# A change to a kernel

A Trainium2 kernel in Tile. Each change is traced through the code before it is run; then its result is given, and at the end why.

## The inputs

From the reference program:

~~~python
D_MODEL = 2048
BATCH = 1
SEQ = 256
DEPTH = 1
DEC_BATCH = 8
DEC_SEQ = 4
PAST_LEN = 256
PAGE_SIZE = 128
D_RNN = D_MODEL // 2
RNN_BLOCKS = 8
RNN_BLK = D_RNN // RNN_BLOCKS
RNN_CONV = 4
LRU_C = 8.0
HEAD_DIM = 128
D_ATT = D_MODEL // 2
N_HEADS = D_ATT // HEAD_DIM
N_KV = 2
HPG = N_HEADS // N_KV
KV_W = 2 * N_KV * HEAD_DIM
CMP_BLOCK = 32
CMP_STRIDE = 16
SLC_BLOCK = 64
TOPK = 8
WINDOW = 512
WIN_Q_BLOCK = 128
D_FF = 3 * D_MODEL
FFN_CONV = 3
D_IN = 2 * D_RNN + D_ATT + 3 * KV_W + 3 * N_HEADS + 2 * D_MODEL
RMS_EPS = 1e-6
NEG = -1e30
FORCE = 1e9
kernel_name = 'hawk_nsa_convffn_step'
~~~

The reference program's inputs, by name, type and shape:

~~~text
x_prompt: float32 [1, 256, 2048]
x_sample: float32 [8, 4, 2048]
cache_kv_cmp: float32 [1, 20, 128, 2, 2, 128]
cache_kv_slc: float32 [1, 20, 128, 2, 2, 128]
cache_kv_win: float32 [1, 8, 256, 2, 2, 128]
state_rnn_h: float32 [1, 8, 1024]
state_rnn_conv: float32 [1, 8, 3, 1024]
state_ffn_conv: float32 [1, 8, 2, 6144]
page_table: int32 [8, 2]
norm_mix: float32 [1, 2048]
w_in: float32 [1, 2048, 8728]
rnn_conv_w: float32 [1, 4, 1024]
rnn_conv_b: float32 [1, 1024]
rnn_wa: float32 [1, 8, 128, 128]
rnn_ba: float32 [1, 1024]
rnn_wx: float32 [1, 8, 128, 128]
rnn_bx: float32 [1, 1024]
rnn_lambda: float32 [1, 1024]
cmp_w: float32 [1, 2, 32, 128, 128]
cmp_pos: float32 [1, 2, 32, 128]
w_proj_rnn: float32 [1, 1024, 2048]
w_proj_att: float32 [1, 1024, 2048]
w_out: float32 [1, 2048, 2048]
norm_ffn: float32 [1, 2048]
ffn_w_gate: float32 [1, 2048, 6144]
ffn_w_up: float32 [1, 2048, 6144]
ffn_conv_w: float32 [1, 3, 6144]
ffn_conv_b: float32 [1, 6144]
ffn_w_down: float32 [1, 6144, 2048]
norm_final: float32 [2048]
~~~

## The kernel

This version passes the check below. Parts that the changes do not touch are left out, as marked.

~~~python
import math
from contextlib import ExitStack
import numpy as np
import concourse.bass as bass
import concourse.tile as tile
from concourse import mybir
from concourse._compat import with_exitstack
F32 = mybir.dt.float32
F32R = mybir.dt.float32r
BF16 = mybir.dt.bfloat16
I32 = mybir.dt.int32
AF = mybir.ActivationFunctionType
ALU = mybir.AluOpType
AX = mybir.AxisListType
PSUM = bass.MemoryType.PSUM
P = 128
D = 2048
NP = 256
NB = 8
TS = 4
NS = NB * TS
N = NP + NS
KD = D // P
DR = 1024
RB = DR // P
NH = 8
NG = 2
HPG = NH // NG
DFF = 6144
FB = DFF // P
NPOOL = 20
EPS = 1e-6
BIG = 1e30
SC = 1.0 / math.sqrt(P)
RW = 3 + NP + NB * (3 + TS)
RC = RW - 3
FW = 2 + NP + NB * (2 + TS)
FC = FW - 2
RS = 320
SLOPE = [2.0 ** -(h + 1) for h in range(NH)]
V_GM, V_GF, V_GL = 0, 16, 32
V_CW, V_CB, V_BA, V_BX, V_LAM = 48, 80, 88, 96, 104
V_FW, V_FB = 112, 256
V_N = 304
C_ID, C_NDP, C_NDC, C_CM, C_SL = 0, 128, 512, 544, 576
C_NDS, C_NDSC, C_SLR, C_REP, C_MP, C_RM = 584, 872, 1000, 1002, 1130, 1134
C_N = 1142
def constants():
    c = np.zeros((P, C_N), np.float32)
    t = np.arange(P)
    c[:, C_ID:C_ID + P] = np.eye(P)
    for o, t0, n in ((0, 0, 128), (128, 128, 256)):
        d = (t[:, None] + t0) - np.arange(n)[None, :]
        c[:, C_NDP + o:C_NDP + o + n] = np.where(d >= 0, -d, -BIG)
    for tb in range(2):
        n = np.arange(16)
        d = (t[:, None] + tb * 128) - (16 * n + 31)[None, :]
        ok = (d >= 0) & (n < 15)[None, :]
        c[:, C_NDC + 16 * tb:C_NDC + 16 * tb + 16] = np.where(ok, -d, -BIG)
        c[:, C_CM + 16 * tb:C_CM + 16 * tb + 16] = ok
    c[:, C_SL:C_SL + 8] = np.array(SLOPE)[None, :]
    b, p, s = t // 16, (t // 4) % 4, t % 4
    c[:, C_NDS:C_NDS + 256] = -(256 + s[:, None] - np.arange(256)[None, :])
    kb, ks = np.arange(NS) // TS, np.arange(NS) % TS
    ok = (b[:, None] == kb[None, :]) & (ks[None, :] <= s[:, None])
    c[:, C_NDS + 256:C_NDS + 288] = np.where(ok, -(s[:, None] - ks[None, :]), -BIG)
    kb, kn = t // 16, t % 16
    ok = (b[:, None] == kb[None, :]) & (kn < 15)[None, :]
    c[:, C_NDSC:C_NDSC + 128] = np.where(ok, -(256 + s[:, None] - (16 * kn + 31)[None, :]), -BIG)
    for g in range(NG):
        c[:, C_SLR + g] = np.array(SLOPE)[g * HPG + p]
    c[b * TS + s, C_REP + t] = 1.0
    c[t, C_MP + p] = 1.0
    c[t, C_RM + t // 16] = 1.0
    return c
@with_exitstack
def body(ctx, tc, a, o):
    nc = tc.nc
    V, S, G, T = nc.vector, nc.scalar, nc.gpsimd, nc.tensor
    ctx.enter_context(tc.manual_schedule())
    cst = ctx.enter_context(tc.tile_pool(name="cst", bufs=1))
    wt = ctx.enter_context(tc.tile_pool(name="wt", bufs=3))
    hp = ctx.enter_context(tc.tile_pool(name="hp", bufs=1))
    tmp = ctx.enter_context(tc.tile_pool(name="tmp", bufs=2))
    ps = ctx.enter_context(tc.tile_pool(name="ps", bufs=2, space=PSUM))
    def bank(tag, bufs):
        return lambda: ps.tile([P, 512], F32, tag=tag, name="ps_" + tag, bufs=bufs)
    psg, pss, pst, pso, psb = bank("g", 2), bank("s", 2), bank("t", 1), bank("o", 1), bank("b", 2)
    def pool(name, side="left", bufs=1):
        cm = tc.tile_pool(name=name, bufs=bufs, side=side, reuse_waits="tile")
        return cm, cm.__enter__()
    def close(cm):
        cm.__exit__(None, None, None)
    def w_tiles(src, shape=(8, P)):
        raw = wt.tile([P, *shape], F32, tag="raw", name="raw", bufs=4)
        if src is not None:
            nc.sync.dma_start(raw, src)
        return raw
    def w_parts(raw):
        shape = list(raw.shape)
        wh = wt.tile(shape, F32R, tag="wh", name="wh", bufs=3)
        wl = wt.tile(shape, F32R, tag="wl", name="wl", bufs=3)
        return wh, wl
    srcs = [a[w][j, i] for w, js in (("wxr", range(RB)), ("wgr", range(RB)), ("wq", range(NH)), ("wks", range(4)),
                                     ("wkw", range(2))) for j in js for i in range(2)]
    srcs += [a["wcm"][0, lh, k] for lh in range(2) for k in range(2)]
    srcs += [a["wkw"][j, i] for j in (2, 3) for i in range(2)] + [a["wgn"]]
    GN = len(srcs) - 1
    srcs += [a["wcm"][1, lh, k] for lh in range(2) for k in range(2)]
    for w, v in (("wga", "wpr"), ("wgb", "wpa")):
        for j in range(KD):
            srcs += [a[w][j, 0], a[w][j, 1], a[v][j]]
    srcs += [a["wo"][j, i] for j in range(KD) for i in range(2)]
    for hf in range(2):
        for f in range(hf * FB // 2, (hf + 1) * FB // 2):
            srcs += [a["wg"][f, 0], a["wg"][f, 1], a["wu"][f, 0], a["wu"][f, 1]]
        srcs += [a["wd"][hf, j, i] for j in range(KD) for i in range(3)]
    raws, ready, at_ = [], [], [0]
    def load_w():
        i = at_[0]
        at_[0] += 1
        while len(ready) < min(i + 3, len(srcs)):
            while len(raws) < min(len(ready) + 4, len(srcs)):
                src = srcs[len(raws)]
                raws.append(w_tiles(src, src.shape[1:]))
            n = len(ready)
            if n == GN:
                w = wt.tile([P, KD, 64], F32R, tag="wh", name="wg2", bufs=3)
                V.memset(w[:, :, 24:32].bitcast(F32), 0.0)
                ready.append((w[:, :, 0:24], w[:, :, 32:56], w))
            else:
                ready.append(w_parts(raws[n]))
            split(*ready[n][:2], raws[n])
        return ready[i]
    def split(hi, lo, src, eng=V):
        S.activation(hi, src, AF.Copy)
        eng.tensor_sub(lo, src, hi.bitcast(F32))
    def split3(part, src):
        rest = ap.tile([P, 512], F32, tag="rest", name="rest", bufs=2)
        shape = part(0).shape
        r = rest[:, :int(np.prod(shape[1:]))]
        if len(shape) == 3:
            r = r.rearrange("p (a b) -> p a b", b=shape[2])
        elif len(shape) == 4:
            r = r.rearrange("p (a b c) -> p a b c", b=shape[2], c=shape[3])
        S.activation(part(0), src, AF.Copy)
        yield r
        S.activation(part(1), r, AF.Copy)
        V.tensor_sub(part(2), r, part(1))
    def mm3(out, wh, wl, xh, xl, first, last):
        T.matmul(out, wh, xh, start=first, stop=False)
        T.matmul(out, wh, xl, start=False, stop=False)
        T.matmul(out, wl, xh, start=False, stop=last)
    def unit(out, n, xh, xl):
        for i in range(n):
            wh, wl = load_w()
            for k in range(8):
                kk = 8 * i + k
                mm3(out, wh[:, k], wl[:, k], xh[:, kk], xl[:, kk], kk == 0, kk == 8 * n - 1)
            if i < n - 1:
                yield
    late = []
    def run(gens, side=None):
        n = 0
        for g in gens:
            old, late[:] = late[:], []
            for _ in g:
                for f in old:
                    f()
                old, late[:] = late[:], []
                for f in (side or {}).get(n, ()):
                    f()
                n += 1
            late[:] = old + late
    vec = cst.tile([P, V_N], F32, name="vec")
    cs = cst.tile([P, C_N], F32, name="cs")
    ones = cst.tile([P, P], F32, name="ones")
    V.memset(ones, 1.0)
    mhalf = cst.tile([P, 4], F32, name="mhalf")
    V.memset(mhalf, -0.5)
    warm = tmp.tile([P, 4], F32, tag="rt", name="warm", bufs=1)
    ident = cs[:, C_ID:C_ID + P]
    def vcol(c, j):
        return vec[:, c + j:c + j + 1]
    def rows(pool, k, name, off, tag=None):
        t = pool.tile([P, k, RS], F32R, tag=tag or name, name=name)
        return t[:, :, off:off + N]
    hh = rows(hp, KD, "hh", 0)
    gap = hp.tile([P, 48], F32, tag="gap", name="gap")
    hl = rows(hp, KD, "hl", 8)
    def norm_in(x, gcol, hi, lo):
        S.activation(hi, x, AF.Copy, scale=gcol)
        V.scalar_tensor_tensor(lo, x, gcol, hi.bitcast(F32), op0=ALU.mult, op1=ALU.subtract)
    def squares(acc, x, first):
        if first:
            G.tensor_mul(acc[:, :N], x, x)
        else:
            sq = tmp.tile([P, N], F32, tag="sx", name="sq", bufs=2)
            G.tensor_mul(sq, x, x)
            G.tensor_add(acc[:, :N], acc[:, :N], sq)
    def new_acc():
        acc = tmp.tile([P, 384], F32, tag="cv", name="acc")
        V.memset(acc[:, N:], 0.0)
        return acc
    def rms_sum(q, acc, first, last):
        for tb in range(3):
            T.matmul(q[:, tb:tb + 1], acc[:, tb * P:(tb + 1) * P], ones[:, 0:1], start=first and tb == 0, stop=last,
                     skip_group_check=True)
    def rms_root(q):
        ms = tmp.tile([P, 4], F32, tag="ms", name="ms", bufs=1)
        V.tensor_scalar(ms[:, :3], q[:, :3], 1.0 / D, EPS, op0=ALU.mult, op1=ALU.add)
        rt = tmp.tile([P, 4], F32, tag="rt", name="rt", bufs=1)
        G.tensor_tensor(rt[:, :3], ms[:, :3], mhalf[:, :3], op=ALU.pow)
        return rt
    def rms_bcast(rt):
        q = pss()
        for tb in range(3):
            n = min(P, N - tb * P)
            T.matmul(q[:, tb * P:tb * P + n], rt[:, tb:tb + 1].to_broadcast([P, P]), ident[:, :n], start=True, stop=True)
        return q
    def rms_rows(q):
        rb = tmp.tile([P, N], F32, tag="rb", name="rb", bufs=1)
        S.activation(rb, q[:, :N], AF.Copy)
        return rb
    def wake(q, n):
        for _ in range(n):
            T.matmul(q[:, :P], ones, ones, start=True, stop=True)
    zcm, zp = pool("zp")
    q_sb = zp.tile([P, NH, N], F32, name="q_sb")
    xcm, xp = pool("xp", side="right")
    acc = new_acc()
    acc2 = q_sb[:, 0:2]
# ... lines 233 to 235 left out
    def x_load(c):
        xc = xp.tile([P, 2, N], F32, tag="xc", name="xc", bufs=3)
        raw = w_tiles(None)
        for k0, k1 in ((0, 1), (1, 2)) if c < 2 else ((0, 2),):
            nc.sync.dma_start(xc[:, k0:k1], a["x"][:, 2 * c + k0:2 * c + k1])
            (nc.sync if c + k0 else nc.scalar).dma_start(raw[:, 4 * k0:4 * k1], a["wkc"][c][:, 4 * k0:4 * k1])
        if c == 5:
            nc.sync.dma_start(vec[:, KD:], a["vec"][:, KD:])
            nc.sync.dma_start(cs, a["cst"])
        return xc, raw
    def x_squares(c, xc):
        i = 0 if c == 0 else 2 + 2 * (c % 2)
        sq = q_sb[:, i:i + 2]
        S.activation(sq, xc, AF.Square)
        return sq
    prev = None
    for c in range(8):
        xc, raw = x_load(c)
        if c == 0:
            S.activation(warm, mhalf, AF.Copy)
        wh, wl = w_parts(raw)
        for k2 in range(2):
            k = 2 * c + k2
            if c == 0:
                w4 = slice(4 * k2, 4 * k2 + 4)
                V.tensor_copy(wh[:, w4], raw[:, w4])
                norm_in(xc[:, k2], vcol(V_GM, k), hh[:, k], hl[:, k])
                V.tensor_sub(wl[:, w4], raw[:, w4], wh[:, w4].bitcast(F32))
                continue
            norm_in(xc[:, k2], vcol(V_GM, k), hh[:, k], hl[:, k])
            if c == 1:
                w4 = slice(4 * k2, 4 * k2 + 4)
                split(wh[:, w4], wl[:, w4], raw[:, w4])
            elif k2 == 0:
                split(wh, wl, raw)
        if prev is not None and c > 1:
            V.tensor_add(acc2, acc2, prev)
        prev = x_squares(c, xc)
        for k2 in range(2):
            k = 2 * c + k2
            if c == 0:
                for n, (w, x) in enumerate(((wh, hh), (wh, hl), (wl, hh))):
                    for j in range(4):
                        T.matmul(kz[j][:, :N], w[:, 4 * k2 + j], x[:, k], start=k == 0 and n == 0, stop=False)
            else:
                for j in range(4):
                    mm3(kz[j][:, :N], wh[:, 4 * k2 + j], wl[:, 4 * k2 + j], hh[:, k], hl[:, k], False, k == KD - 1)
    close(xcm)
    ycm, yp = pool("yp")
    kcm, kp = pool("kp", side="right")
    kv = [(yp if i else kp).tile([P, 4, N], F32, name=f"kv{i}") for i in range(3)]
    gt = yp.tile([56, N], F32, name="gt")
    kc = [yp.tile([P, NG, 9, 16], F32, name=f"kc{c}") for c in range(2)]
    yh = yp.tile([P, RB, N], F32R, name="yh")
    yl = yp.tile([P, RB, N], F32R, name="yl")
    rcm, rp = pool("rp", side="right")
    xr = rp.tile([P, RB, RW], F32, name="xr")
    gr = rp.tile([P, RB, N], F32, name="gr")
    st = rp.tile([P, RB, NB, 3], F32, name="st")
    h0 = rp.tile([P, RB, NB], F32, name="h0")
    A = rp.tile([P, RB, RW], F32, name="A")
    B = rp.tile([P, RB, RW], F32, name="B")
    C = rp.tile([P, RB, RW], F32, name="C")
    orn = rp.tile([P, RB, 36], F32, name="orn")
    nc.sync.dma_start(st, a["rcs"])
    nc.sync.dma_start(h0, a["rh0"])
    rb = None
    def samp(t):
        return t[:, :, 3 + NP:].rearrange("p k (b t) -> p k b t", t=3 + TS)
    def ptok(t):
        return t.rearrange("p (b t) -> p b t", t=TS)
# ... lines 307 to 310 left out
    def xr_out(j, q):
        V.tensor_mul(xr[:, j, 3:3 + NP], q[:, :NP], rb[:, :NP])
        V.tensor_mul(xs[:, j, :, 3:], ptok(q[:, NP:N]), ptok(rb[:, NP:]))
    qx = [psg(), psg()]
    lam = vec[:, V_LAM:V_LAM + 8]
    lt = [rp.tile([P, 8], F32, name=f"lt{i}") for i in range(6)]
    sp4 = rp.tile([P, 8], F32, name="sp4")
    mone = rp.tile([P, 1], F32, name="mone")
    V.memset(mone, -1.0)
    def r_lam0():
        V.tensor_scalar(lt[0], lam, -1.0, None, op0=ALU.mult)
        V.tensor_tensor(lt[1], lam, lt[0], op=ALU.min)
        S.activation(lt[2], lt[1], AF.Exp)
    def r_lam1():
        V.tensor_scalar(lt[3], lt[2], 2.0, None, op0=ALU.add)
        V.reciprocal(lt[3], lt[3])
        V.tensor_mul(lt[3], lt[3], lt[2])
        V.tensor_mul(lt[4], lt[3], lt[3])
        V.tensor_scalar(lt[5], lt[4], 1.0 / 19.0, None, op0=ALU.mult)
        for n in (17, 15, 13, 11, 9, 7, 5, 3):
            V.scalar_tensor_tensor(lt[5], lt[5], 1.0 / n, lt[4], op0=ALU.add, op1=ALU.mult)
        V.scalar_tensor_tensor(lt[5], lt[5], 1.0, lt[3], op0=ALU.add, op1=ALU.mult)
        V.tensor_scalar(lt[0], lt[0], 0.0, 4.0, op0=ALU.max, op1=ALU.mult)
        V.scalar_tensor_tensor(sp4, lt[5], 8.0, lt[0], op0=ALU.mult, op1=ALU.add)
# ... lines 335 to 355 left out
    pt_i = cst.tile([1, 2 * NB], I32, name="pt_i")
    nc.sync.dma_start(pt_i, a["pt"])
    pages = []
    def page(i):
        return bass.ds(pages[i], 1)
    def unit_xr(j):
        q = psg()
        yield from unit(q[:, :N], 2, hh, hl)
        xr_out(j, q)
        yield
    def unit_gr(j):
        q = psg()
        yield from unit(q[:, :N], 2, hh, hl)
        V.tensor_mul(gr[:, j], q[:, :N], rb)
        yield
    def unit_q(j):
        q = psg()
        yield from unit(q[:, :N], 2, hh, hl)
        V.scalar_tensor_tensor(q_sb[:, j], q[:, :N], SC / SLOPE[j], rb, op0=ALU.mult, op1=ALU.mult)
        yield
    def unit_kv(br, j):
        q = psg()
        yield from unit(q[:, :N], 2, hh, hl)
        V.tensor_mul(kv[br][:, j], q[:, :N], rb)
        if j == 3:
            nc.gpsimd.dma_start(o[f"kv{br}"], kv[br])
        yield
    cvs = {}
    def r_conv0(j):
        cv = tmp.tile([P, RC], F32, tag="cv", name="cv")
        S.activation(cv, xr[:, j, 3:3 + RC], AF.Identity, scale=vcol(V_CW + 24, j), bias=vcol(V_CB, j))
        wab = rp.tile([P, 2, P], F32, tag="wab", name="wab", bufs=2)
        nc.gpsimd.dma_start(wab, a["wab"][j])
        cvs[j] = cv, wab
    def r_conv1(j):
        cv = cvs[j][0]
        for w in range(3):
            V.scalar_tensor_tensor(cv, xr[:, j, w:w + RC], vcol(V_CW + 8 * w, j), cv, op0=ALU.mult, op1=ALU.add)
    def r_parts(j):
        cv, wab = cvs[j]
        cvp = [rp.tile([P, RC], F32R, tag=f"cv{i}", name=f"cv{i}", bufs=2) for i in range(2)]
        wp = [rp.tile([P, 2, P], F32R, tag=f"wab{i}", name=f"wab{i}", bufs=2) for i in range(2)]
        split(*cvp, cv, G)
        split(*wp, wab, G)
        cvs[j] = cv, wp, cvp
    def r_gate0(j):
        cv, wp, cvp = cvs[j]
        q = pss(), pss()
        for i in range(2):
            mm3(q[i][:, :RC], wp[0][:, i], wp[1][:, i], *cvp, True, True)
        cvs[j] = cv, *q
    def r_gate1(j):
        cv, pr, pi = cvs[j]
        S.activation(A[:, j, :RC], pr[:, :RC], AF.Sigmoid, bias=vcol(V_BA, j))
        S.activation(C[:, j, :RC], pi[:, :RC], AF.Sigmoid, bias=vcol(V_BX, j))
        S.activation(A[:, j, :RC], A[:, j, :RC], AF.Tanh, scale=sp4[:, j:j + 1])
        G.tensor_mul(C[:, j, :RC], C[:, j, :RC], cv)
        G.tensor_scalar(B[:, j, :RC], A[:, j, :RC], 1.0, None, op0=ALU.add)
    def r_gate2(j):
        V.reciprocal(B[:, j, :RC], B[:, j, :RC])
    def r_gate3(j):
        S.activation(B[:, j, :RC], B[:, j, :RC], AF.Identity, scale=2.0, bias=mone)
    def r_sqrt(j):
        S.activation(A[:, j:j + 2, :RC], A[:, j:j + 2, :RC], AF.Sqrt)
    def r_gelu(j):
        S.activation(gr[:, j:j + 2], gr[:, j:j + 2], AF.Gelu_apprx_tanh)
    def r_scan0(j):
        V.scalar_tensor_tensor(A[:, j, :RC], B[:, j, :RC], 1.0, A[:, j, :RC], op0=ALU.add, op1=ALU.mult)
        V.tensor_mul(A[:, j, :RC], A[:, j, :RC], C[:, j, :RC])
    def r_scan1(j):
        V.tensor_tensor_scan(C[:, j, :NP], B[:, j, :NP], A[:, j, :NP], 0.0, op0=ALU.mult, op1=ALU.add)
    def r_samples():
        for t in range(TS):
            pv = h0 if t == 0 else samp(C)[:, :, :, t - 1]
            V.tensor_mul(samp(C)[:, :, :, t], samp(B)[:, :, :, t], pv)
            V.tensor_add(samp(C)[:, :, :, t], samp(C)[:, :, :, t], samp(A)[:, :, :, t])
        G.tensor_copy(orn[:, :, 0:1], C[:, :, NP - 1:NP])
        G.tensor_copy(orn[:, :, 1:9], samp(C)[:, :, :, TS - 1])
        G.tensor_copy(orn[:, :, 9:12], xr[:, :, NP:NP + 3])
        for j in range(RB):
            G.tensor_copy(orn[:, j, 12:36].rearrange("p (b t) -> p b t", t=3), xs[:, j, :, TS:TS + 3])
        nc.gpsimd.dma_start(o["rnn"], orn)
    def r_out0(j):
        y = gr[:, j]
        V.tensor_mul(y[:, :NP], C[:, j, :NP], y[:, :NP])
        V.tensor_mul(ptok(y[:, NP:]), samp(C)[:, j, :, 0:TS], ptok(y[:, NP:]))
    def r_out1(j):
        split(yh[:, j], yl[:, j], gr[:, j])
    side = {}
    def at(n, f, *args):
        side.setdefault(n, []).append(lambda: f(*args))
    for j in range(RB):
        for i, f in ((0, r_conv0), (1, r_conv1), (2, r_parts), (3, r_gate0), (4, r_gate1), (6, r_gate2), (7, r_gate3)):
# ... lines 449 to 457 left out
    at(37, r_samples)
    run([unit_xr(j) for j in range(2, RB)] + [unit_gr(j) for j in range(RB)] + [unit_q(j) for j in range(NH)], side)
    close(rcm)
    ccm, cp = pool("cp", side="right")
    zero = cp.tile([P, 2], F32R, name="zero")
    V.memset(zero.bitcast(F32), 0.0)
    pos = cp.tile([P, 2, 32], F32, name="pos")
    nc.gpsimd.dma_start(pos, a["pos"])
    def cmp_load(c, b):
        if not pages:
            pages.extend(nc.sync.value_load(pt_i[0:1, i:i + 1], min_val=0, max_val=NPOOL - 1) for i in range(2 * NB))
        sg = cp.tile([P, 2, 16, 16], F32, tag="sg", name="sg", bufs=8)
        for pg in range(2):
            nc.sync.dma_start(sg[:, pg], a["cmp"][page(2 * b + pg), c].rearrange("o p l n -> (o p) l n"))
        sgs[c, b] = sg
    sgs, chs = {}, {}
    def cmp_rows(t, b):
        return t[:, :, 2:290].rearrange("p l (a x s) -> p a l x s", a=2, s=9)[:, :, :, :, b]
    def cmp_prompt(t, g):
        return t[:, :, 2:290].rearrange("p l (n g s) -> p l n g s", g=2, s=9)[:, :, :, g, 8]
    def cmp_tiles(c, lh):
        ch = cp.tile([P, 8, 292], F32R, tag="ch", name="ch", bufs=2)
        cl = cp.tile([P, 8, 292], F32R, tag="cl", name="cl", bufs=2)
        l0 = 8 * lh
        for g in range(NG):
            split(cmp_prompt(ch, g), cmp_prompt(cl, g),
                  kv[0][:, c * 2 + g, :NP].rearrange("p (n l) -> p l n", l=16)[:, l0:l0 + 8, :])
        for k in range(2):
            for g in range(2):
                split(ch[:, :, 290 * k + g], cl[:, :, 290 * k + g], pos[:, c, 16 * k + l0:16 * k + l0 + 8])
        chs[c, lh] = ch, cl
    def cmp_split(c, lh, b):
        (ch, cl), sg = chs[c, lh], sgs[c, b]
        split(cmp_rows(ch, b), cmp_rows(cl, b), sg[:, :, 8 * lh:8 * lh + 8, :])
# ... lines 492 to 507 left out
    def cmp_out(c, pc):
        pb = tmp.tile([P, 2], F32, tag="pb", name="pb")
        V.tensor_copy(pb, pc[:, 0:2])
        V.tensor_add(pb, pc[:, 272:274], pb)
        for g in range(NG):
            V.tensor_scalar(kc[c][:, g, :, 0:15], pc[:, 2:272].rearrange("p (n g s) -> p s n g", s=9, g=2)[:, :, :, g],
                            pb[:, 0:1], None, op0=ALU.add)
    def unit_gn():
        w = load_w()[2]
        q = psg()
        for k in range(KD):
            T.matmul(q[:56, :N], w[:, k, 0:56], hh[:, k], start=k == 0, stop=False)
            T.matmul(q[:56, :N], w[:, k, 0:56], hl[:, k], start=False, stop=k == KD - 1)
        V.tensor_mul(gt, q[:56, :N], rb[:56])
        yield
    V.memset(kc[0], 0.0)
    V.memset(kc[1], 0.0)
    side = {}
    at(0, cmp_tiles, 0, 0)
    at(1, cmp_tiles, 0, 1)
# ... lines 528 to 537 left out
    run([unit_kv(1, j) for j in range(4)] + [unit_kv(2, 0), unit_kv(2, 1), unit_cmp(0), unit_kv(2, 2), unit_kv(2, 3),
                                             unit_gn(), unit_cmp(1)], side)
    close(ccm)
    close(kcm)
    mcm, mp = pool("mp", side="right")
    mA = mp.tile([P, KD, N], F32, name="mA")
    acm, ap = pool("ap")
    def unit_gate(w, j):
        q = psg()
        yield from unit(q[:, :N], 2, hh, hl)
        th = tmp.tile([P, N], F32, tag="th", name="th")
        V.tensor_mul(th, q[:, :N], rb)
        S.activation(th, th, AF.Tanh, scale=0.5)
        return th
    def part_a(j):
        th = yield from unit_gate(a["wga"], j)
        yield
        q = psg()
        yield from unit(q[:, :N], 1, yh, yl)
        V.scalar_tensor_tensor(mA[:, j], th, 1.0, q[:, :N], op0=ALU.add, op1=ALU.mult)
        yield
    gts = ap.tile([P, 3, 24], F32, name="gts")
    gs = ap.tile([P, 6], F32, name="gs")
    def p_gates():
        gq = pst()
        V.memset(gts, 0.0)
        for tb in range(3):
            n = min(P, N - tb * P)
            T.transpose(gq[:n, tb * 64:tb * 64 + 56], gt[:, tb * P:tb * P + n], ident[:56, :56])
        for tb in range(3):
            n = min(P, N - tb * P)
            S.activation(gts[:n, tb], gq[:n, tb * 64:tb * 64 + 24], AF.Copy)
            V.tensor_add(gts[:n, tb], gq[:n, tb * 64 + 32:tb * 64 + 56], gts[:n, tb])
        S.activation(gts, gts, AF.Tanh, scale=0.5)
        V.tensor_scalar(gts, gts, 0.5, 0.5, op0=ALU.mult, op1=ALU.add)
    def p_rows():
        gq = pst()
        T.matmul(gq[:, :24], cs[:NS, C_REP:C_REP + P], gts[:NS, 2], start=True, stop=True)
        so = tmp.tile([P, NB, 16], F32, tag="sx", name="so", bufs=2)
        gsr = so.rearrange("p a b -> p (a b)")[:, :24].rearrange("p (x h) -> p x h", h=HPG)
        V.tensor_mul(gsr, gq[:, :24].rearrange("p (x h) -> p x h", h=HPG),
                     cs[:, C_MP:C_MP + HPG].unsqueeze(1).to_broadcast([P, 6, HPG]))
        V.tensor_reduce(gs, gsr, axis=AX.X, op=ALU.add)
    qs = ap.tile([P, NG, NB, 16], F32, name="qs")
    qr = ap.tile([P, NG, NB, 3, 16], BF16, name="qr")
    def p_queries():
        for g in range(NG):
            V.tensor_copy(qs[:, g].rearrange("p b (h t) -> p b h t", t=TS),
                          q_sb[:, g * HPG:(g + 1) * HPG, NP:].rearrange("p h (b t) -> p b h t", t=TS))
    def p_queries3():
        for g in range(NG):
            for r in split3(lambda x: qr[:, g, :, x], qs[:, g]):
                V.tensor_sub(r, qs[:, g], qr[:, g, :, 0])
    vn = ap.tile([P, 2, NG, 2, P], F32, name="vn")
    vs = ap.tile([NS, 2, NG, P], F32, name="vs")
    def p_values(br, g):
        q = psb()
        for tb in range(2):
            T.transpose(q[:, tb * P:(tb + 1) * P], kv[br][:, 2 + g, tb * P:(tb + 1) * P], ident)
        T.transpose(q[:NS, 256:384], kv[br][:, 2 + g, NP:], ident)
        S.activation(vn[:, br - 1, g], q[:, :256].rearrange("p (b e) -> p b e", b=2), AF.Copy)
        S.activation(vs[:, br - 1, g], q[:NS, 256:384], AF.Copy)
    vcs = ap.tile([P, NG, P], F32, name="vcs")
    vcp = ap.tile([P, NH, P], F32, name="vcp")
    def p_cmp_copy():
        vr = pct[:, :P].rearrange("p (h n) -> p h n", n=16)
        for h in range(NH):
            G.tensor_copy(vr[:, h], kc[1][:, h // HPG, 8])
    def p_cmp_values():
        vr = pct[:, :P].rearrange("p (h n) -> p h n", n=16)
        q = pss()
        for g in range(NG):
            T.transpose(q[:, P + g * P:2 * P + g * P], kc[1][:, g, 0:8].rearrange("p b n -> p (b n)"), ident)
        T.transpose(q[:, 0:P], vr.rearrange("p h n -> p (h n)"), ident)
        rest = ap.tile([P, 512], F32, tag="rest", name="vc", bufs=2)
        S.activation(rest[:, :P], q[:, :P], AF.Copy)
        G.tensor_mul(vcp, rest[:, :P].unsqueeze(1).to_broadcast([P, NH, P]),
                     cs[:, C_RM:C_RM + NH].unsqueeze(2).to_broadcast([P, NH, P]))
        S.activation(vcs, q[:, P:3 * P].rearrange("p (g e) -> p g e", g=2), AF.Copy)
    pcs = ap.tile([P, 2, NH, 16], F32, name="pcs")
    t16 = ap.tile([P, 2, NH], F32, name="t16")
    pct = ap.tile([P, NP], F32, name="pct")
    def p_cmp_score(h0):
        if h0 == 0:
            sx["pc"] = pss()
        for h in range(h0, h0 + 2):
            for tb in range(2):
                T.matmul(sx["pc"][:, tb * 128 + h * 16:tb * 128 + h * 16 + 16], q_sb[:, h, tb * P:(tb + 1) * P],
                         kc[0][:, h // HPG, 8], start=True, stop=True)
    def p_cmp_soft():
        q = sx["pc"]
        for tb in range(2):
            V.tensor_add(pcs[:, tb], q[:, tb * 128:tb * 128 + 128].rearrange("p (h n) -> p h n", n=16),
                         cs[:, C_NDC + 16 * tb:C_NDC + 16 * tb + 16].unsqueeze(1).to_broadcast([P, NH, 16]))
        V.tensor_reduce(t16, pcs, axis=AX.X, op=ALU.max)
        for tb in range(2):
            G.tensor_sub(pcs[:, tb], pcs[:, tb], t16[:, tb].unsqueeze(2).to_broadcast([P, NH, 16]))
            G.tensor_mul(pcs[:, tb], pcs[:, tb], cs[:, C_SL:C_SL + 8].unsqueeze(2).to_broadcast([P, NH, 16]))
    def p_cmp_exp():
        S.activation(pcs, pcs, AF.Exp)
    def p_cmp_mask():
        def rows(tb):
            return cs[:, C_CM + 16 * tb:C_CM + 16 * tb + 16].unsqueeze(1).to_broadcast([P, NH, 16])
        for tb in range(2):
            G.tensor_mul(pcs[:, tb], pcs[:, tb], rows(tb))
    def p_cmp_norm():
        V.tensor_reduce(t16, pcs, axis=AX.X, op=ALU.add)
        V.tensor_scalar(t16, t16, 1e-30, None, op0=ALU.max)
        V.reciprocal(t16, t16)
        V.tensor_mul(t16, t16, gts[:, 0:2, 0:8])
        for tb in range(2):
            G.tensor_mul(pcs[:, tb], pcs[:, tb], t16[:, tb].unsqueeze(2).to_broadcast([P, NH, 16]))
    def p_cmp_turn():
        q = pss()
        for tb in range(2):
            T.transpose(q[:, tb * P:(tb + 1) * P], pcs[:, tb].rearrange("p h n -> p (h n)"), ident)
        S.activation(pct, q[:, :NP], AF.Copy)
    def soft0(key, sp, segs, nd, scale, gates):
        pr = ap.tile([P, 384], F32, tag="pr", name="pr", bufs=5)
        both = ap.tile([P, 4], F32, tag="mx", name="mx", bufs=5)
        mx, sm = both[:, 0:2], both[:, 2:4]
        for i, (s0, s1) in enumerate(segs):
            V.tensor_tensor_reduce(pr[:, s0:s1], sp[:, s0:s1], nd[:, s0:s1], 1.0, -3e38, op0=ALU.add, op1=ALU.max,
                                   accum_out=mx[:, i:i + 1])
        V.tensor_scalar(mx[:, :len(segs)], mx[:, :len(segs)], scale, -1.0, op0=ALU.mult, op1=ALU.mult)
        sx[key] = pr, mx, sm, segs, scale, gates
    def soft1(key):
        pr, mx, sm, segs, scale, gates = sx[key]
        for i, (s0, s1) in enumerate(segs):
            S.activation(pr[:, s0:s1], pr[:, s0:s1], AF.Exp, scale=scale, bias=mx[:, i:i + 1], accum_out=sm[:, i:i + 1])
    def soft2(key):
        pr, mx, sm, segs, scale, gates = sx[key]
        n = len(segs)
        V.tensor_scalar(sm[:, :n], sm[:, :n], 1e-30, None, op0=ALU.max)
        V.reciprocal(sm[:, :n], sm[:, :n])
        V.tensor_mul(sm[:, :n], sm[:, :n], gates)
    def soft3(key):
        pr, mx, sm, segs, scale, gates = sx[key]
        for i, (s0, s1) in enumerate(segs):
            S.activation(pr[:, s0:s1], pr[:, s0:s1], AF.Copy, scale=sm[:, i:i + 1])
    sx, pts, heads, pTs = {}, {}, {}, {}
    def h_score(h, br):
        g = h // HPG
        sp = pss()
        kT = kv[br][:, g]
        T.matmul(sp[:, 0:128], q_sb[:, h, 0:P], kT[:, 0:P], start=True, stop=True)
        T.matmul(sp[:, 128:384], q_sb[:, h, P:NP], kT[:, 0:NP], start=True, stop=True)
        soft0((h, br), sp, ((0, 128), (128, 384)), cs[:, C_NDP:C_NDP + 384], SLOPE[h], gts[:, 0:2, br * 8 + h])
    def h_turn(h, br):
        q = pst()
        for i in range(3):
            T.transpose(q[:, i * P:(i + 1) * P], sx[h, br][0][:, i * P:(i + 1) * P], ident)
        pTs[h, br] = ap.tile([P, 384], F32, tag="pT", name="pT", bufs=2)
        S.activation(pTs[h, br], q[:, :384], AF.Copy)
    def h_value(h, br):
        g = h // HPG
        if br == 1:
            heads[h] = pso()
        ot, pT = heads[h], pTs[h, br]
        T.matmul(ot[:, :NP], vn[:, br - 1, g, 0], pT[:, 0:NP], start=br == 1, stop=False)
        T.matmul(ot[:, P:NP], vn[:, br - 1, g, 1], pT[:, NP:384], start=False, stop=False)
        if br == 2:
            T.matmul(ot[:, :NP], vcp[:, h], pct, start=False, stop=True)
            S.activation(q_sb[:, h, :NP], ot[:, :NP], AF.Copy)
    def kslc(t, b):
        for pg in range(2):
            nc.sync.dma_start(t[:, pg], a["slk"][page(2 * b + pg)].rearrange("o p g t -> (o p) g t"))
    def vslc(t, b):
        for pg in range(2):
            nc.sync.dma_start(t[:, pg], a["slv"][page(2 * b + pg)].rearrange("o p g t -> (o p) g t"))
    def kwin(t, b):
        nc.sync.dma_start(t, a["wik"][b])
    def vwin(t, b):
        nc.sync.dma_start(t, a["wiv"][b])
    def s_load(kind, load, b):
        sx["raw", kind, b] = ap.tile([P, 2, NG, P], F32, tag="kt", name="kt", bufs=2)
        load(sx["raw", kind, b], b)
    def s_parts0(kind, b):
        raw = sx["raw", kind, b]
        k3 = ap.tile([P, 3, 2, NG, P], BF16, tag="k3", name="k3", bufs=3)
        g = split3(lambda x: k3[:, x], raw)
        G.tensor_sub(next(g), raw, k3[:, 0])
        sx[kind, b] = k3, g
    def s_parts1(kind, b):
        k3, g = sx[kind, b]
        for _ in g:
            pass
    def s_key(br, b):
        if b == 3:
            sx["ss"] = ap.tile([P, NG, 2, NB, 16], F32, tag="ss", name="ss")
        if b % 4 == 0:
            sx["s"] = [psb(), psb()]
        k3 = sx[f"k{br}", b][0]
        for g in range(NG):
            sT = sx["s"][g][:, :384].rearrange("p (a b x r) -> p a b x r", a=2, b=4, x=3)
            for pg in range(2):
                for x in range(3):
                    T.matmul(sT[:, pg, b % 4], k3[:, x, pg, g], qr[:, g, b], start=x == 0, stop=x == 2)
        if b % 4 == 3:
            for g in range(NG):
                sT = sx["s"][g][:, :384].rearrange("p (a b x r) -> p a b x r", a=2, b=4, x=3)
                V.tensor_reduce(sx["ss"][:, g, :, b - 3:b + 1], sT.rearrange("p a b x r -> p a b r x"), axis=AX.X,
                                op=ALU.add)
    def s_soft(br, g):
        ss = sx["ss"][:, g].rearrange("p a b r -> p (a b r)")
        sp = pss()
        for pg in range(2):
            T.transpose(sp[:, pg * P:(pg + 1) * P], ss[:, pg * P:(pg + 1) * P], ident)
        T.matmul(sp[:, 256:288], qs[:, g].rearrange("p b r -> p (b r)"), kv[br][:, g, NP:], start=True, stop=True)
        soft0(("p", br, g), sp, ((0, 288),), cs[:, C_NDS:C_NDS + 288], cs[:, C_SLR + g:C_SLR + g + 1],
              gs[:, br * 2 + g:br * 2 + g + 1])
    def s_turn(br, g):
        pr = sx["p", br, g][0]
        q = pss()
        for pg in range(2):
            T.transpose(q[:, pg * P:(pg + 1) * P], pr[:, pg * P:(pg + 1) * P], ident)
        T.transpose(q[:NS, 256:384], pr[:, 256:288], ident)
        pT = ap.tile([P, 2, NB, 3, 16], BF16, tag=f"pTs{br}{g}", name="pTs")
        pN = ap.tile([NS, NB, 16], F32, tag=f"pNs{br}{g}", name="pNs")
        src = q[:, :256].rearrange("p (a b r) -> p a b r", a=2, r=16)
        gen = split3(lambda x: pT[:, :, :, x], src)
        r = next(gen)
        V.tensor_copy(pN, q[:NS, 256:384].rearrange("p (b r) -> p b r", r=16))
        V.tensor_sub(r, src, pT[:, :, :, 0])
        pts[br, g] = (pT, pN, gen)
    def s_turn1(br, g):
        for _ in pts[br, g][2]:
            pass
    def s_cmp_soft(g):
        sp = pss()
        T.matmul(sp[:, :P], qs[:, g].rearrange("p b r -> p (b r)"), kc[0][:, g, 0:8].rearrange("p b n -> p (b n)"),
                 start=True, stop=True)
        soft0(("c", g), sp, ((0, 128),), cs[:, C_NDSC:C_NDSC + P], cs[:, C_SLR + g:C_SLR + g + 1], gs[:, g:g + 1])
    pcT = ap.tile([P, NG, NB, 16], F32, name="pcT")
    def s_cmp_turn():
        qt = pss()
        for g in range(NG):
            T.transpose(qt[:, g * P:(g + 1) * P], sx["c", g][0][:, :P], ident)
        V.tensor_copy(pcT, qt[:, :256].rearrange("p (g b r) -> p g b r", g=2, r=16))
    def s_first():
        sx["o"] = [psb()[:, :384].rearrange("p (b x r) -> p b x r", b=NB, x=3) for _ in range(NG)]
        for g in range(NG):
            ot = sx["o"][g]
            T.matmul(ot[:, :, 0], vcs[:, g], pcT[:, g], start=True, stop=False, skip_group_check=True)
            T.matmul(ot[:, :, 0], vs[:, 0, g], pts[1, g][1], start=False, stop=False, skip_group_check=True)
    def s_first2():
        for g in range(NG):
            T.matmul(sx["o"][g][:, :, 0], vs[:, 1, g], pts[2, g][1], start=False, stop=False, skip_group_check=True)
    def s_value(br, b):
        v3 = sx[f"v{br}", b][0]
        for g in range(NG):
            for pg in range(2):
                for x in range(3):
                    T.matmul(sx["o"][g][:, b], v3[:, x, pg, g], pts[br, g][0][:, pg, b], start=False,
                             stop=br == 2 and pg == 1 and x == 2, skip_group_check=True)
    def s_last():
        for g in range(NG):
            dst = q_sb[:, g * HPG:(g + 1) * HPG, NP:].rearrange("p h (b t) -> p b h t", t=TS)
            so = tmp.tile([P, NB, 16], F32, tag="sx", name="so", bufs=2)
            S.activation(so, sx["o"][g][:, :, 2], AF.Copy)
            V.tensor_add(so, sx["o"][g][:, :, 1], so)
            V.tensor_add(dst, sx["o"][g][:, :, 0].rearrange("p b (h t) -> p b h t", t=TS),
                         so.rearrange("p b (h t) -> p b h t", t=TS))
    side = {}
    at(0, p_queries)
    at(0, p_values, 1, 0)
    at(1, p_values, 1, 1)
    at(0, p_gates)
    at(1, p_queries3)
    at(2, p_values, 2, 0)
    at(3, p_values, 2, 1)
    for i in range(4):
        at(i, p_cmp_score, 2 * i)
    at(3, p_cmp_soft)
    at(3, p_cmp_copy)
    at(4, p_rows)
    at(5, p_cmp_exp)
    at(6, p_cmp_mask)
    at(6, p_cmp_values)
    at(8, p_cmp_norm)
    at(10, p_cmp_turn)
    for br, kind, load, n in ((1, "k1", kslc, 1), (2, "k2", kwin, 11), (1, "v1", vslc, 26), (2, "v2", vwin, 34)):
        for b in range(NB):
            m = n + b + (b // 4 if kind[0] == "k" else 0)
            at(m + 5, s_key if kind[0] == "k" else s_value, br, b)
    for i in range(2 * NH):
        n, h, br = 4 + int(i * 2.5), i // 2, 1 + i % 2
        at(n, h_score, h, br)
        at(n + 1, soft1, (h, br))
        at(n + 2, soft2, (h, br))
        at(n + 3, soft3, (h, br))
        at(n + 5, h_turn, h, br)
        at(n + 6, h_value, h, br)
    for g in range(NG):
        for n, key, first, last in ((15 + 2 * g, ("p", 1, g), (s_soft, 1, g), (s_turn, 1, g)),
                                    (25 + 2 * g, ("p", 2, g), (s_soft, 2, g), (s_turn, 2, g)),
                                    (7 + g, ("c", g), (s_cmp_soft, g), None)):
            at(n, *first)
            at(n + 1, soft1, key)
            at(n + 2, soft2, key)
            at(n + 3, soft3, key)
            if last:
                at(n + 5, *last)
                at(n + 6, s_turn1, *last[1:])
    at(12, s_cmp_turn)
    side.setdefault(30, []).insert(0, s_first)
    side.setdefault(38, []).insert(0, s_first2)
    for br, kind, load, n in ((1, "k1", kslc, 1), (2, "k2", kwin, 11), (1, "v1", vslc, 26), (2, "v2", vwin, 34)):
        for b in range(NB):
            m = n + b + (b // 4 if kind[0] == "k" else 0)
            at(m + 3, s_parts1, kind, b)
            at(m + 2, s_parts0, kind, b)
            at(m + 1, s_load, kind, load, b)
    at(46, s_last)
    run([part_a(j) for j in range(KD)], side)
    close(acm)
    close(ycm)
    fcm, fp = pool("fp", side="right")
    x2 = fp.tile([P, KD, N], F32, name="x2")
    fco = fp.tile([P, FB, 18], F32, name="fco")
    for c in range(4):
        nc.gpsimd.dma_start(x2[:, 4 * c:4 * c + 4], a["x"][:, 4 * c:4 * c + 4])
    fst = fp.tile([P, FB, 2 * NB], F32, name="fst")
    nc.gpsimd.dma_start(fst, a["fst"])
    ucm, up = pool("up")
    mh = rows(up, KD, "mh", 32)
    ml = rows(up, KD, "ml", 24)
    oh = rows(up, NH, "oh", 32)
    ol = rows(up, NH, "ol", 24)
    def o_parts():
        for h in range(NH):
            split(oh[:, h], ol[:, h], q_sb[:, h])
    def part_b(j):
        th = yield from unit_gate(a["wgb"], j)
        yield
        q = psg()
        yield from unit(q[:, :N], 1, oh, ol)
        m = tmp.tile([P, N], F32, tag="sx", name="m", bufs=2)
        V.scalar_tensor_tensor(m, th, 1.0, q[:, :N], op0=ALU.add, op1=ALU.mult)
        G.tensor_add(m, m, mA[:, j])
        late.append(lambda: split(mh[:, j], ml[:, j], m))
        yield
    run([part_b(j) for j in range(KD)], {0: [o_parts]})
    h2h = rows(hp, KD, "h2h", 0, "hh")
    h2l = rows(hp, KD, "h2l", 8, "hl")
    acc = new_acc()
    def unit_o(j):
        q = psg()
        yield from unit(q[:, :N], 2, mh, ml)
        V.scalar_tensor_tensor(x2[:, j], q[:, :N], 0.5, x2[:, j], op0=ALU.mult, op1=ALU.add)
        late.append(lambda: o_next(j))
        yield
    def o_next(j):
        norm_in(x2[:, j], vcol(V_GF, j), h2h[:, j], h2l[:, j])
        squares(acc, x2[:, j], j == 0)
    run([unit_o(j) for j in range(KD)])
    close(ucm)
    close(zcm)
    gcm, gp = pool("gp")
    gh = rows(gp, FB // 2, "gh", 32)
    gl = rows(gp, FB // 2, "gl", 24)
    def ffn_gate(f, qg):
        u = tmp.tile([P, FW], F32, tag="sx", name="u", bufs=2)
# ... lines 901 to 907 left out
        cv = tmp.tile([P, FW], F32, tag="cv", name="cv")
# ... lines 909 to 913 left out
    def ffn_conv(f, u, cv):
        for w in range(2):
            V.scalar_tensor_tensor(cv[:, :FC], u[:, w:w + FC], vcol(V_FW + 48 * w, f), cv[:, :FC], op0=ALU.mult, op1=ALU.add)
        S.activation(cv[:, :FC], cv[:, :FC], AF.Gelu_apprx_tanh)
    def ffn_up(i, qu, cv):
        t = tmp.tile([P, N], F32, tag="th", name="t")
        V.tensor_mul(t, qu[:, :N], rb)
        V.tensor_mul(t[:, :NP], t[:, :NP], cv[:, :NP])
        V.tensor_mul(ptok(t[:, NP:]), ptok(t[:, NP:]), cv[:, 2 + NP:].rearrange("p (b t) -> p b t", t=2 + TS)[:, :, 0:TS])
        late.append(lambda: split(gh[:, i], gl[:, i], t))
    def unit_ffn(f, i):
        qg = psg()
        yield from unit(qg[:, :N], 2, h2h, h2l)
        cv = ffn_gate(f, qg)
        yield
        qu = psg()
        yield from unit(qu[:, :N], 2, h2h, h2l)
        ffn_up(i, qu, cv)
        yield
    def flush():
        for f in late:
            f()
        late.clear()
# ... lines 937 to 955 left out
    def unit_d(hf, j, post):
        q = psg()
        yield from unit(q[:, :N], 3, gh, gl)
        V.tensor_add(x2[:, j], q[:, :N], x2[:, j])
        if post:
            post(j)
        yield
    run([unit_ffn(f, f) for f in range(1, FB // 2)])
    run([unit_d(0, j, None) for j in range(KD)])
    run([unit_ffn(f, f - FB // 2) for f in range(FB // 2, FB)])
    nc.gpsimd.dma_start(o["ffn"], fco)
    acc = new_acc()
    ex = tmp.tile([P, 384], F32, tag="cv", name="ex")
    V.memset(ex[:, N:], 0.0)
    def post(j):
        if j == KD - 1:
            S.activation(ex[:, :N], x2[:, j], AF.Square)
        else:
            squares(acc, x2[:, j], j == 0)
        S.activation(x2[:, j], x2[:, j], AF.Copy, scale=vcol(V_GL, j))
# ... lines 976 to 983 left out
    for n, (eng, j0, j1) in enumerate(((V, 0, 1), (V, 1, 2), (V, 2, 3), (G, 3, 4), (V, 4, 6), (G, 6, 7), (V, 7, 9), (V, 9, 11),
                                       (G, 11, 12), (V, 12, 14), (V, 14, 15), (V, 15, 16))):
        y = x2[:, j0:j1]
        eng.tensor_mul(y, y, (rb if eng is G else q[:, :N]).unsqueeze(1).to_broadcast([P, j1 - j0, N]))
        (nc.sync, nc.scalar)[n % 2].dma_start(o["y"][:, j0:j1], y)
    close(gcm)
    close(fcm)
    close(mcm)
def _ca(v):
    return np.ascontiguousarray(v)
def _blocks(w):
    k, m = w.shape
    return _ca(w.reshape(k // 1024, 8, P, m // P, P).transpose(3, 0, 2, 1, 4))
def _cols(v, n):
    return v.reshape(n, P).T
# ... lines 999 to 1040 left out
OUTS = {
# ... lines 1042 to 1044 left out
def unpack(g):
    y = g["y"].transpose(2, 1, 0).reshape(N, D)
    res = [_ca(y[:NP]).reshape(1, NP, D), _ca(y[NP:]).reshape(NB, TS, D)]
    kv = [g[f"kv{i}"].transpose(2, 1, 0).reshape(N, 2, NG, P) for i in range(3)]
    p = [_ca(k[:NP]).reshape(1, 1, NP, 2, NG, P) for k in kv]
    s = [_ca(k[NP:]).reshape(1, NB, TS, 2, NG, P) for k in kv]
    s[2] = np.concatenate([g["win"].reshape(1, NB, NP - TS, 2, NG, P), s[2]], 2)
    rn = g["rnn"].transpose(2, 1, 0).reshape(36, DR)
    ff = g["ffn"].transpose(2, 1, 0).reshape(18, DFF)
    p += [_ca(rn[0]).reshape(1, 1, DR), _ca(rn[9:12]).reshape(1, 1, 3, DR), _ca(ff[:2]).reshape(1, 1, 2, DFF)]
    s += [_ca(rn[1:9]).reshape(1, NB, DR), _ca(rn[12:]).reshape(1, NB, 3, DR), _ca(ff[2:]).reshape(1, NB, 2, DFF)]
    return tuple(res + p + s)
def kernel(**inputs):
# ... lines 1058 to 1062 left out
    for name, v in packed.items():
        arrays[f"in_{name}_dram"] = v
        a[name] = nc.dram_tensor(f"in_{name}_dram", v.shape, mybir.dt.from_np(v.dtype), kind="ExternalInput").ap()
    for name, shape in OUTS.items():
        o[name] = nc.dram_tensor(f"out_{name}_dram", shape, F32, kind="ExternalOutput").ap()
# ... lines 1068 to 1072 left out
~~~

## The check

Each version is built for the chip and then run in the instruction-level simulator with its race detector on. The run must end, and the outputs must be finite and agree with the reference within bounds. A version can fail by a data race, a semaphore race, a deadlock, NaN or inf, wrong values, a read of memory that it has not written, or a refusal by the build. The simulator fills memory that was never written with NaN and refuses most reads of bytes that still belong to an earlier tile. Tile gives a tile its slot at its first write; tiles of one tag take their slots in the order in which the code first writes them, while other ready work may be reordered; a deadlock over slots is found when the kernel is built.

## Change 1, to the kernel above

~~~diff
--- before.py
+++ after.py
@@ -92,7 +92,7 @@
     def close(cm):
         cm.__exit__(None, None, None)
     def w_tiles(src, shape=(8, P)):
-        raw = wt.tile([P, *shape], F32, tag="raw", name="raw", bufs=4)
+        raw = wt.tile([P, *shape], F32, tag="raw", name="raw", bufs=3)
         if src is not None:
             nc.sync.dma_start(raw, src)
         return raw
@@ -120,7 +120,7 @@
         i = at_[0]
         at_[0] += 1
         while len(ready) < min(i + 3, len(srcs)):
-            while len(raws) < min(len(ready) + 4, len(srcs)):
+            while len(raws) < min(len(ready) + 3, len(srcs)):
                 src = srcs[len(raws)]
                 raws.append(w_tiles(src, src.shape[1:]))
             n = len(ready)
@@ -687,7 +687,7 @@
         q = pst()
         for i in range(3):
             T.transpose(q[:, i * P:(i + 1) * P], sx[h, br][0][:, i * P:(i + 1) * P], ident)
-        pTs[h, br] = ap.tile([P, 384], F32, tag="pT", name="pT", bufs=2)
+        pTs[h, br] = ap.tile([P, 384], F32, tag="pT", name="pT", bufs=1)
         S.activation(pTs[h, br], q[:, :384], AF.Copy)
     def h_value(h, br):
         g = h // HPG
@@ -714,7 +714,7 @@
         load(sx["raw", kind, b], b)
     def s_parts0(kind, b):
         raw = sx["raw", kind, b]
-        k3 = ap.tile([P, 3, 2, NG, P], BF16, tag="k3", name="k3", bufs=3)
+        k3 = ap.tile([P, 3, 2, NG, P], BF16, tag="k3", name="k3", bufs=4)
         g = split3(lambda x: k3[:, x], raw)
         G.tensor_sub(next(g), raw, k3[:, 0])
         sx[kind, b] = k3, g
@@ -801,54 +801,56 @@
     side = {}
     at(0, p_queries)
     at(0, p_values, 1, 0)
-    at(1, p_values, 1, 1)
+    at(0, p_values, 1, 1)
     at(0, p_gates)
+    at(0, p_cmp_score, 0)
+    at(0, p_cmp_score, 2)
     at(1, p_queries3)
     at(2, p_values, 2, 0)
-    at(3, p_values, 2, 1)
-    for i in range(4):
-        at(i, p_cmp_score, 2 * i)
+    at(2, p_values, 2, 1)
+    at(2, p_rows)
+    at(2, p_cmp_score, 4)
+    at(2, p_cmp_score, 6)
     at(3, p_cmp_soft)
     at(3, p_cmp_copy)
-    at(4, p_rows)
+    at(4, p_cmp_values)
     at(5, p_cmp_exp)
     at(6, p_cmp_mask)
-    at(6, p_cmp_values)
     at(8, p_cmp_norm)
     at(10, p_cmp_turn)
-    for br, kind, load, n in ((1, "k1", kslc, 1), (2, "k2", kwin, 11), (1, "v1", vslc, 26), (2, "v2", vwin, 34)):
+    samples = ((1, "k1", kslc, 6), (2, "k2", kwin, 14), (1, "v1", vslc, 24), (2, "v2", vwin, 34))
+    for br, kind, load, n in samples:
         for b in range(NB):
-            m = n + b + (b // 4 if kind[0] == "k" else 0)
-            at(m + 5, s_key if kind[0] == "k" else s_value, br, b)
+            at(n + b // 2 * 2 - 2, s_parts1, kind, b)
     for i in range(2 * NH):
-        n, h, br = 4 + int(i * 2.5), i // 2, 1 + i % 2
+        n, h, br = 4 + 2 * (i + i // 4), i // 2, 1 + i % 2
         at(n, h_score, h, br)
         at(n + 1, soft1, (h, br))
         at(n + 2, soft2, (h, br))
         at(n + 3, soft3, (h, br))
-        at(n + 5, h_turn, h, br)
+        at(n + 4, h_turn, h, br)
         at(n + 6, h_value, h, br)
     for g in range(NG):
-        for n, key, first, last in ((15 + 2 * g, ("p", 1, g), (s_soft, 1, g), (s_turn, 1, g)),
-                                    (25 + 2 * g, ("p", 2, g), (s_soft, 2, g), (s_turn, 2, g)),
-                                    (7 + g, ("c", g), (s_cmp_soft, g), None)):
+        for n, key, first, last in ((14 + 2 * g, ("p", 1, g), (s_soft, 1, g), (s_turn, 1, g)),
+                                    (22 + 2 * g, ("p", 2, g), (s_soft, 2, g), (s_turn, 2, g)),
+                                    (6 + 2 * g, ("c", g), (s_cmp_soft, g), None)):
             at(n, *first)
             at(n + 1, soft1, key)
             at(n + 2, soft2, key)
             at(n + 3, soft3, key)
             if last:
-                at(n + 5, *last)
-                at(n + 6, s_turn1, *last[1:])
+                at(n + 4, *last)
+                at(n + 5, s_turn1, *last[1:])
     at(12, s_cmp_turn)
-    side.setdefault(30, []).insert(0, s_first)
-    side.setdefault(38, []).insert(0, s_first2)
-    for br, kind, load, n in ((1, "k1", kslc, 1), (2, "k2", kwin, 11), (1, "v1", vslc, 26), (2, "v2", vwin, 34)):
+    at(24, s_first)
+    at(34, s_first2)
+    for br, kind, load, n in samples:
         for b in range(NB):
-            m = n + b + (b // 4 if kind[0] == "k" else 0)
-            at(m + 3, s_parts1, kind, b)
-            at(m + 2, s_parts0, kind, b)
-            at(m + 1, s_load, kind, load, b)
-    at(46, s_last)
+            m = n + b // 2 * 2
+            at(m, s_key if kind[0] == "k" else s_value, br, b)
+            at(m - 3, s_parts0, kind, b)
+            at(m - 4, s_load, kind, load, b)
+    at(42, s_last)
     run([part_a(j) for j in range(KD)], side)
     close(acm)
     close(ycm)
~~~

### Trace

1. The hunks in order.
 - `raw` goes from `bufs=4` to 3 (pool `wt`).
 - The `load_w` prefetch goes from `len(ready) + 4` to `+ 3`.
 - `pT` goes from 2 to 1 slots (pool `ap`).
 - `k3` goes from 3 to 4 slots (pool `ap`).
 - The first side calls move: `p_values`, `p_cmp_score`, `p_rows` (4 to 2), `p_cmp_values` (6 to 4).
 - A `samples` table registers `s_parts1` at `n + b // 2 * 2 - 2`, ahead of the head loops.
 - Head, score, turn and value steps are renumbered.
 - `s_first`, `s_first2` and `s_last` are at 24, 34 and 42.
 - `s_key`/`s_value`, `s_parts0` and `s_load` are at m, m-3 and m-4, two samples per step. This touches tags `kt`, `k3`, `rest`, `ss`, `pr`, `mx` and the PSUM tags `s`, `b`, `t`, `o`.

2. Weight prefetch. With n = `len(ready)`, the inner loop holds `raws` n, n+1, n+2. At n=0 that is raws 0 to 2. At n=1, raw 3 takes the slot of raw 0, whose reads were issued by `split(*ready[n][:2], raws[n])` in the trip before. A middle trip, n=100, loads raw 102 into the slot of raw 99, already split. At the end `min(..., len(srcs))` stops it. The `x_load` tiles are each used within their own c. Three slots suffice.

3. Space. `raw` drops 8·128·4 = 4096 bytes per partition. `pT` drops 1536, and `k3` gains 3·2·2·128·2 = 3072. The total falls by 2560 bytes, so no space question arises.

4. Step count. `part_a` yields once inside the two-part gate unit, once after `th`, and once at its end. That is 3 × 16 = 48 steps, 0 to 47. The latest side call is head i=15: n = 4 + 2·(15+3) = 40, with `h_value` at 46. Nothing is lost past the end.

5. Early PSUM. `sx["pc"] = pss()` comes at step 0 with h0=0, then h0=2 in the same step, and 4 and 6 at step 2. `p_cmp_soft` reads at step 3. `p_queries`, both `p_values` calls and `p_gates` at step 0 use `psb` and `pst`, each evacuated in place. `p_rows` at 2 reads `gts` from step 0. `p_cmp_values` at 4 reads `pct`, written by `p_cmp_copy` at 3, and `p_cmp_turn` rewrites it at 10. Data order holds here.

6. Sample dates. k1 (n=6): m = 6,6,8,8,10,10,12,12, with loads at 2,2,4,4,.., parts0 at 3,3,5,5,.., parts1 at 4,4,6,6,.. and keys at m. `kt` has 2 slots: two loads at step 2, both read at 3, the next pair at 4. `k3` has 4: pairs at 3 and 5, and the pair at 7 reuses the pair whose keys ran at 6. k2's first pair at 11 reuses the pair from 7, keyed at 10. Both tags close.

7. Does `rest` (`bufs=2`) also hold? `split3` takes one `rest` tile per generator. In `s_parts0`, `G.tensor_sub(next(g), raw, k3[:, 0])` first writes it. Its readers `S.activation(part(1), r, AF.Copy)` and `V.tensor_sub(part(2), r, part(1))` run only in `s_parts1`.
 - Step 1: `p_queries3` takes two and finishes both.
 - Step 3: parts0 for b=0 and b=1, so both slots are live with readers outstanding.
 - Step 4: the list order is registration order. `at(4, p_cmp_values)` stands above the `samples` loop, so it is first, before `s_parts1("k1", 0)` and `("k1", 1)`.
 `p_cmp_values` does `rest = ap.tile([P, 512], F32, tag="rest", name="vc", bufs=2)` and then `S.activation(rest[:, :P], q[:, :P], AF.Copy)`. It needs a third slot.

8. What frees that slot? The tile of b=0 is released after all its accessors, among them the ScalarE copy into part(1), issued later on the same engine. `tc.manual_schedule()` is on, so code order is taken as ScalarE's order. The Trainium skill's PSUM page says the ScalarE queue is strict FIFO. The `vc` activation therefore waits for an instruction queued behind it, and the wait closes on itself.

9. Did the old dates have this? k1 had n=1, so parts0 for b=2 was at 5 and its parts1 at 6. `p_cmp_values` at 6 found only one live `rest` tile and took the other slot. The pairing of samples removes the spare slot, so the difference is real.

10. Other users of `rest`: `s_turn` at 18, 20, 26, 28 with `s_turn1` one step later. At 18 the k2 pair from 17 has its parts1 first, since the parts1 loop is registered above the turn loop. At 26 the v1 pair from 25 likewise. `s_turn1` at 21 and 27 is registered before the parts0 of those steps. Those close; only step 4 has the wrong order.

11. `pT` with one slot: i=0 turns at 8 and is used at 10. i=1 turns at 10, and i=0's calls are registered earlier, so the value precedes the new write. The last pair, values at 44 and 46 with a turn at 44, has the same order. `pso` is opened at the even i's value and copied out at the odd i's, before the next.

12. `pr` with 5 slots: at step 10, i=1 is turned before i=3 scores, leaving heads 2 and 3 plus two `c` tiles, four live. At 16: heads 4, 5 and two `p` tiles. It fits. `mx` lasts no longer than its `soft3`, also within 5.

13. `ss` with one slot: k1's last reduce is at 12, and `s_soft(1, g)` reads at 14 and 16. `s_key(2, 3)` takes a new tile at 16, registered after `s_soft(1, 1)`. k2 ends at 20, read at 22 and 24. `psb`: k keys end at 20, `s_first` takes both banks at 24 ahead of `s_value(1, 0)`, and `s_first2` at 34 follows the turns of 26 and 28. Values end at 40, before `s_last` at 42.

14. Weighing. The circular wait over `rest` at side step 4 does not depend on timing: two live tiles, a third first write, and the freeing reader behind it on ScalarE. The one doubt is whether the builder might let the ready part(1) copies pass the blocked activation, which manual scheduling speaks against. No other fault turned up. The forecast is a slot deadlock, found when the kernel is built.

Verdict before the run: it deadlocks (chance of passing: 9 in 100).

### Result

The version deadlocked.

~~~text
DeadlockException: Deadlock detected!
Tile vc_3742 (needed by I-3743, InstActivation from kernel.py::613) is waiting for a slot of tag 'rest' of pool 'ap' (bufs=2); all of that tag's slots are held by rest_3698, rest_3702.
Tile raw_3808 (needed by I-3809, InstDMACopy from kernel.py::97) is waiting for a slot of tag 'raw' (without tag= or offset=, a tile's tag is its name) of pool 'wt' (bufs=3); all of that tag's slots are held by raw_3652, raw_3705, raw_3765.
Tile ps_s_3847 (needed by I-3848, InstMatmult from kernel.py::683) is waiting for a slot of tag 's' of pool 'ps' (bufs=2); all of that tag's slots are held by ps_s_3738, ps_s_3750.
If the tiles on a line above must be live at the same time, raise bufs= for their tag or give some of them another tag.
  line 1070, in kernel: with tile.TileContext(nc) as tc:
~~~

## Trying a fix

Steps 7 and 8 found it: `vc_3742` is the `p_cmp_values` tile, and `rest_3698` and `rest_3702` belong to the k1 pair from step 3. The `raw` and `ps_s` lines follow from the block. Registering `p_cmp_values` after the `s_parts1` loop needs no extra slot.

~~~diff
--- before.py
+++ after.py
@@ -814,5 +814,4 @@
     at(3, p_cmp_soft)
     at(3, p_cmp_copy)
-    at(4, p_cmp_values)
     at(5, p_cmp_exp)
     at(6, p_cmp_mask)
@@ -823,4 +822,5 @@
         for b in range(NB):
             at(n + b // 2 * 2 - 2, s_parts1, kind, b)
+    at(4, p_cmp_values)
     for i in range(2 * NH):
         n, h, br = 4 + 2 * (i + i // 4), i // 2, 1 + i % 2
~~~

At side step 4 both `s_parts1` calls now precede the `vc` activation, so both `rest` tiles can be released first. The `vc` tile's last reader also precedes the `s_parts0` pair of step 5. `vcp` and `vcs` are first used at 12 and 24. No tile grows. The remaining risk is a second fault in the later dates, though recounting `pr`, `pT`, `k3`, `kt` and the PSUM tags shows none. Chance of passing: 88 in 100.

The patched version passed the check.

The run confirms that the patch cures the fault for the check, and the block over `raw` and `s` went with it; the patched version was not run on a chip. All three slot counts of the change stay. It gives up the head start of `vc` over the `part(1)` copies within step 4. `at(5, p_cmp_values)` would, by the code, also serve, since step 5's `s_parts0` calls are registered later; no run tested that.

## Why change 1 failed

The rule is that a tile's first write waits for a free slot of its tag, so under `tc.manual_schedule()` the reader that frees the slot must not stand behind that write in an engine's order, directly or through what it waits for. The first half comes from the check's description and the message, the order from the code. Before the change `p_cmp_values` ran at 6, where only sample 2's `rest` was live, and the second slot was free.

On a chip. The build stops while the instructions are being ordered, so no program exists and nothing reaches a chip.

The trace in hindsight. The forecast was right, by the right cause. Steps 7 and 8 decided it. Step 9's contrast with the old dates recounts correctly. Step 5 is false in "`p_queries`, both `p_values` calls and `p_gates` at step 0 use `psb` and `pst`": `p_queries` only copies `q_sb` into `qs` and takes no PSUM bank. The first run settles step 14's doubt: the builder did not let the part(1) copies pass the blocked activation. The patched version keeps the new dates of every side call and both `rest` slots, so its pass agrees with step 14's finding of no other fault. In step 12, "heads 2 and 3" and "heads 4, 5" count the loop index `i`, not the head `h`; the counts of four live tiles hold. The deciding steps rest on printed lines alone; step 2's count of `raw` takes it that the left-out lines hold no other tile of that tag.

To carry over. When side work is re-timed into pairs under manual scheduling, count the live tiles of every shared tag at each step, including a tile taken under another name (`vc` on tag `rest`), and follow registration order within the step to see whether the freeing reader comes before or after the new first write.
